# A change to a kernel

A Trainium2 kernel in raw Bass. Each change is traced through the code before it is run; then its result is given, and at the end why.

## The inputs

From the reference program:

~~~python
D_MODEL = 1024
BATCH = 1
SEQ = 512
DEPTH = 1
HEAD_DIM = 64
N_HEADS = D_MODEL // HEAD_DIM
NSA_HEADS = N_HEADS // 2
SWA_HEADS = N_HEADS - NSA_HEADS
NSA_KV = 2
NSA_GROUP = NSA_HEADS // NSA_KV
SWA_KV = 2
SWA_GROUP = SWA_HEADS // SWA_KV
MIX_WIDTH = (NSA_HEADS + SWA_HEADS) * HEAD_DIM
SWA_WINDOW = 128
NSA_WINDOW = 512
CMP_LEN = 32
CMP_STRIDE = 16
CMP_HIDDEN = 256
SLC_BLOCK = 64
SLC_TOPK = 16
NSA_BRANCHES = 3
BAND_QBLOCK = 128
SLC_QCHUNK = 64
D_FF = 2816
CONV_WIDTH = 3
ROPE_THETA = 10000.0
RMS_EPS = 1e-6
NEG = -1e30
BIG = 1e9
IN_SIZES = [
    NSA_HEADS * HEAD_DIM,
    NSA_KV * HEAD_DIM, NSA_KV * HEAD_DIM,
    NSA_KV * HEAD_DIM, NSA_KV * HEAD_DIM,
    NSA_KV * HEAD_DIM, NSA_KV * HEAD_DIM,
    NSA_HEADS * NSA_BRANCHES,
    SWA_HEADS * HEAD_DIM,
    SWA_KV * HEAD_DIM, SWA_KV * HEAD_DIM,
]
IN_WIDTH = int(sum(IN_SIZES))
IN_SPLITS = [int(v) for v in np.cumsum(IN_SIZES)[:-1]]
DEPTH_2 = 2
BLOCK_Q = 128
EPS = 1e-6
NEG_INF = -1e30
def setup_inputs(seed=0):
    out = dict(first_inputs(seed))
    for name, value in second_inputs(seed + 1).items():
        if name != "x":
            out[name + "_2"] = value
    return out
def setup_inputs(seed=0):
    import zlib
    import numpy as np
    out = dict(_drawn_inputs(seed))
    spreads = {}
    factors = {'swa_sinks': 6.745,
     'conv_b': 2.997,
     'l0_mla_q_a_norm_2': 8.0,
     'l0_mla_kv_a_norm_2': 2.849,
     'l0_mla_q_norm_2': 8.0,
     'l0_mla_k_norm_2': 8.0,
     'l1_fox_q_norm_2': 4.805,
     'l1_fox_k_norm_2': 5.897}
    for name, (base, spread) in spreads.items():
        noise = np.random.default_rng([zlib.crc32(name.encode()), seed]).standard_normal(out[name].shape)
        drawn = base * np.exp(spread * noise) if base else spread * noise
        out[name] = __import__('jax').numpy.asarray(drawn.astype(out[name].dtype))
    for name, factor in factors.items():
        out[name] = (out[name] * factor).astype(out[name].dtype)
    return out
~~~

## The kernel

This version passes the check below. Parts that the changes do not touch are left out, as marked.

~~~python
from contextlib import ExitStack
import concourse.bass as bass
from concourse import mybir
P = 128
SEQ = 512
D = 1024
NT = SEQ // P
KD = D // P
DFF = 2816
KF = DFF // P
HD = 64
EPS = 1e-6
# ... lines 13 to 16 left out
QR, KVR, ROPE = 256, 128, 32
MQK = 96
CMP, CMPS = 32, 16
# ... lines 20 to 33 left out
class Order:
    def __init__(self, sem):
        self.sem, self.n, self.base, self.before, self.newest = sem, 0, 0, 0, None
# ... lines 37 to 40 left out
    def done(self, sem, value):
        self.newest = (sem, value)
        return sem, 1
    def latest(self):
        return self.newest
    def enter(self, j, per):
        self.before, self.n = self.n, 0
        self.base = self.before + j * per
    def leave(self, count, per):
        assert self.n == per, f"{self.n} steps in the loop's body"
        self.n, self.base = self.before + count * per, 0
def build(nc, A, out):
# ... lines 53 to 67 left out
    for what in ("tp", "hi", "lo"):
        share("norm", what, [(p, 2 * NT) for p in NORMS])
    share("norm", "sq", [(p, NT if p in WHOLE else 2 * NT) for p in RMS])
    share("norm", "var", [(p, NT) for p in RMS])
    share("norm", "y", [(p, NT) for p in RMS])
    share("norm", "xn", [(p, NT) for p in RMS])
# ... lines 74 to 85 left out
    def at(name, value):
        name, start = shared.get(name, (name, 0))
        return sem(name), value + start
# ... lines 89 to 91 left out
    def bank(b, n=W, at=0, rows=P):
        return ps[0:rows, b * W + at:b * W + at + n]
# ... lines 94 to 104 left out
    band = sb("band", [P, P], BF16)
# ... lines 106 to 130 left out
    xt_hi = sb("xt_hi", [P, KD, SEQ], F32R, lay)
    xt_lo = sb("xt_lo", [P, KD, SEQ], F32R, lay)
# ... lines 133 to 136 left out
    prob_t = sb("prob_t", [P, 2, SEQ], F32, lay)
# ... lines 138 to 145 left out
    x_hold = sb("x_hold", [P, 2 * KD, SEQ], F32, lay)
# ... lines 147 to 197 left out
    turn = sb("turn", [P, NT, ROPE // 2], F32, u)
# ... lines 199 to 215 left out
    phases = {}
    for name, n in (("in1", 5), ("cmp", 2), ("out1", 2), ("up1", 11), ("down1", 6), ("in2", 4), ("mla", 1),
                    ("out2", 2), ("up2", 11), ("down2", 6), ("in3", 7), ("out3", 2), ("up3", 11), ("down3", 6)):
        phases[name] = Phase(name, g, n)
# ... lines 220 to 223 left out
    def sp_slab(e, n, parts):
        if not isinstance(n, int) or n >= 2:
            e.wait_ge(split, 2 * n - 2)
        for off, src in parts:
            k, c = src.shape[1], src.shape[2]
# ... lines 229 to 233 left out
            e.dma_start(dst, src).then_inc(raw_full[n_slot(n)], 32 // len(parts))
# ... lines 235 to 238 left out
    def sp_group(e, grp, slabs, stride=W):
        STRIDE[0] = stride
        for s, parts in enumerate(slabs):
            SLOT[0] = s
            sp_slab(e, 4 * grp + s, parts)
# ... lines 244 to 278 left out
    def _(e):
        ph = phases
# ... lines 281 to 365 left out
    def _(e):
# ... lines 367 to 369 left out
        for m in (causal, strict, band):
# ... lines 371 to 381 left out
        sel(band[:, :], ALU.is_ge, NEG, -1, [[1, P]], -1)
# ... lines 383 to 386 left out
        ph = phases
# ... lines 388 to 450 left out
    def emptied(e, name, plan, i):
        _, _, k, count = plan[i]
        e.wait_ge(*at(f"{name}_tp{k}", count))
# ... lines 454 to 457 left out
    def pe_turn(e, name, plan, c, tok_waits):
# ... lines 459 to 461 left out
        for i, (cc, (off, w, _, _), _, _) in enumerate(plan):
# ... lines 463 to 468 left out
            m.then_inc(sem(f"{name}_tp"), 1)
    def pe_project(e, name, chunks, plan, tok_waits, xt, turn, lag):
        g0 = phases[name].g0
        def tile(c, s, t, n):
            for k in range(2):
                hi, lo = x_model(2 * s + k, t)
                m = mm3(e, bank(EVEN[t], n), hi, lo, w_hi[:, s, k * W:k * W + n], w_lo[:, s, k * W:k * W + n],
                        s == 0 and k == 0, s == 3 and k == 1)
            if s == 3 and t < 3:
                m.then_inc(sem(f"{name}_acc"), 1)
            return m
        def slab_there(c, s):
            e.wait_ge(split, 2 * (4 * (g0 + c) + s + 1))
# ... lines 482 to 488 stand in the diff
                for t in range(3):
                    if s == 0:
                        if t >= NT - lag:
                            turn(t)
                        input_there(t)
                    tile(0, s, t, chunks[0])
                if s == 1:
                    turn(3)
            input_there(3)
            for s in range(4):
                tile(0, s, 3, chunks[0]).then_inc(slab_used, 1)
        for c in range(1, len(chunks)):
            for s in range(4):
                slab_there(c, s)
                for t in range(NT):
                    if s == 0:
                        e.wait_ge(*at(f"{name}_copy", 4 * c - 3 + t))
                    m = tile(c, s, t, chunks[c])
# ... lines 507 to 509 left out
        pe_turn(e, name, plan, len(chunks) - 1, tok_waits(len(chunks) - 1))
    def x_model(k, t):
# ... lines 512 to 529 left out
            return (ODD, EVEN)[c][t]
        return 4 * c + t
    def pe_to_xt(e, name, src, ready, t):
        e.wait_ge(*ready(t))
        for q in range(2):
            i = 2 * t + q
            if i >= 4 and name in ("n1", "x2", "x3"):
                e.wait_ge(*at(f"{name}_lo", i - 3))
            for k in range(4):
# ... lines 539 to 555 stand in the diff
        for i, k in enumerate(kt):
            hi, lo = x_of(k, t)
            m = mm3(e, bank(out_bank(name, c, t)), hi, lo, w_hi[:, s % 4, i * W:(i + 1) * W],
                    w_lo[:, s % 4, i * W:(i + 1) * W], k == 0, k == last)
        if k == last and t < 3:
            m.then_inc(sem(f"{name}_acc"), 1)
        return m
    def pe_slabs(e, name, c, s0, kts, x_of, hid=None):
        phase = phases[name]
        per = phase.groups // 2
        last = DOWN_KTS[-1][-1] if hid else KD - 1
        for s, kt in enumerate(kts, s0):
# ... lines 568 to 570 left out
            for t in range(NT):
                m = slab_tile(e, name, c, s, kt, x_of, last, t)
            m.then_inc(slab_used, 1)
    def pe_tiles(e, name, c, s0, kts, x_of, last, after):
        phase = phases[name]
        per = phase.groups // 2
        for t in range(NT):
            for s, kt in enumerate(kts, s0):
                if t == 0:
                    e.wait_ge(split, 2 * (4 * (per * c + phase.g0) + s) + 2)
                m = slab_tile(e, name, c, s, kt, x_of, last, t)
                if t == 3:
                    m.then_inc(slab_used, 1)
            if after:
                after(t)
# ... lines 586 to 595 stand in the diff
        for c in range(2):
            pe_slabs(e, name, c, 0, DOWN_KTS[:8] if c else DOWN_KTS, x_hidden, up)
        pe_tiles(e, name, 1, 8, DOWN_KTS[8:], x_hidden, KF - 1, pe_after(turn_next, lag))
    OUT_KTS = [(2 * s, 2 * s + 1) for s in range(4)]
    DOWN_KTS = [(2 * s, 2 * s + 1) for s in range(10)] + [(20,), (21,)]
    def pe_up(e, name, xt, turn, lag):
        g0 = phases[name].g0
        def tile(odd, s, j, T):
            for k in range(2):
                kt = 2 * s + k
                m = mm3(e, bank((ODD if odd else EVEN)[j], T.stop - T.start, T.start),
                        w_hi[:, s, k * W + j * P:k * W + (j + 1) * P], w_lo[:, s, k * W + j * P:k * W + (j + 1) * P],
                        xt_hi[:, kt, T], xt_lo[:, kt, T], kt == 0, kt == KD - 1)
            return m
# ... lines 610 to 619 left out
        for T, tiles in ((slice(0, SEQ // 2), 2), (slice(SEQ // 2, SEQ), 4)):
            e.wait_ge(*at(f"{xt}_lo", 2 * tiles))
            for s in range(4):
# ... lines 623 to 629 left out
                    m.then_inc(slab_used, 1)
                elif s == 3:
                    for t in range(NT - lag, NT):
                        turn(t)
        with e.Fori(0, 5) as j:
            chunk(2 * j + 1, 1)
            chunk(2 * j + 2, 0)
    def columns(ap3, hd):
        return lambda kt: (ap3[:, kt, hd * HD:(hd + 1) * HD] if isinstance(hd, int)
# ... lines 639 to 644 stand in the diff
            hh, i = k // 4, 3 - k % 4
            k0, k1 = span(cfg, i)
            n = (k1 - k0) * P
            if k % 4 == 0:
                e.wait_ge(*at(f"{name}_q", 2 * j + (hh + 1)))
            o = bank(k % 4, n)
            e.matmul(o, q_st[0:cfg["dh"], hh, i * P:(i + 1) * P], cfg["k"](2 * j + hh)[:, k0 * P:k1 * P],
                     start=True, stop=False)
            last = k1 - k0 - 1
            if cfg["band"] and i > 0:
                e.matmul(bank(k % 4, P), ident_b[:, :], band[:, :], start=False, stop=False)
            e.matmul(bank(k % 4, P, last * P), ident_b[:, :], cfg["mask"][:, :], start=False, stop=True).then_inc(
                sem(f"{name}_qk"), 1)
        def turn_probs(j, k):
            k0, k1 = span(cfg, 3 - k % 4)
            e.wait_ge(*at(f"{name}_p", 8 * j + (k + 1)))
            for x in range(k1 - k0):
                m = e.transpose(bank(4 + k % 2, P, x * P), prob[:, k % 4, x * P:(x + 1) * P], ident[:, :])
            m.then_inc(sem(f"{name}_tp"), 1)
        def values(j, k):
            k0, k1 = span(cfg, 3 - k % 4)
            v = cfg["v"](2 * j + k // 4)
            e.wait_ge(*at(f"{name}_pt", 8 * j + (k + 1)))
            e.wait_ge(*at(f"{name}_ofree", 8 * j + (k + 1)))
            for x in range(k1 - k0):
                m = e.matmul(bank(6 + k % 2, HD), prob_t[:, k % 2, x * P:(x + 1) * P], v(k0 + x),
                             start=x == 0, stop=x == k1 - k0 - 1)
            m.then_inc(sem(f"{name}_pv"), 1)
        for s, v in cfg["start"]:
# ... lines 674 to 691 stand in the diff
    att = {
        "nsa": dict(name="nsa", iters=8, look=2, dh=HD, band=False, mask=causal,
                    k=lambda hd: heads(kt1, hd // 4 + 2), v=lambda hd: columns(v1, hd // 4),
                    start=[at("cat_fin", NT), at("in1_tpa", 13), at("in1_tpd", 13), at("in1_copy", 20)]),
        "swa": dict(name="swa", iters=4, look=2, dh=HD, band=True, mask=causal,
                    k=lambda hd: heads(kt1, hd // 4 + 6), v=lambda hd: columns(v1, hd // 4 + 4),
                    start=[at("nsa_ofree", 66)]),
        "att2": dict(name="att2", iters=4, look=2, dh=MQK, band=False, mask=causal,
                     k=lambda hd: heads(km, hd), v=lambda hd: columns(v2, hd),
                     start=[at("mla_tpa", 8), at("mla_tpd", 8), at("mla_copy", 16)]),
        "stk": dict(name="stk", iters=4, look=3, dh=HD, band=False, mask=strict,
                    k=lambda hd: heads(ksb, hd), v=lambda hd: columns(v2, hd + 8),
                    start=[at("att2_ofree", 34)]),
        "fox": dict(name="fox", iters=8, look=2, dh=HD + 2, band=False, mask=causal,
# ... lines 706 to 709 left out
    def _(e):
# ... lines 711 to 722 left out
        def turn(name):
            return lambda t: pe_to_xt(e, name, xn_of, xn_ready(name), t)
        tokd = {0: 4, 1: 8, 2: 12, 3: 16, 4: 20}
        pe_project(e, "in1", [n for _, n in IN1], t_plan(T_IN1),
                   lambda c: [at("in1_copy", 4 * c + 4), at("in1_tok", tokd[c])], "n0", turn("n0"), NT)
# ... lines 728 to 730 left out
        g0 = phases["cmp"].g0
# ... lines 732 to 774 left out
        pe_out(e, "out1", "n1_lo", turn("n1"), turn("n3"), 2)
        pe_up(e, "up1", "n3", turn("n3"), 2)
        pe_down(e, "down1", "up1", turn("n5"), 2)
        pe_project(e, "in2", [n for _, n in IN2], t_plan(T_IN2),
                   lambda c: [at("in2_copy", 4 * c + 4)] + [at("in2_tok", 4)] * (c == 0), "n5", turn("n5"), 2)
# ... lines 780 to 782 left out
        gm = phases["mla"].g0
        for c in range(4):
            e.wait_ge(split, 2 * (4 * gm + c + 1))
            n = 384 if c < 2 else W
            for t in range(NT):
                if c > 0:
                    e.wait_ge(*at("mla_copy", 4 * c - 3 + t))
                elif t == 0:
# ... lines 791 to 807 left out
        pe_out(e, "out2", "x2_lo", lambda t: pe_to_xt(e, "x2", lambda t: v2[:, t, :], lambda t: at("stk_ofree", 34), t),
               turn("n6"), 1)
        pe_up(e, "up2", "n6", turn("n6"), 1)
        pe_down(e, "down2", "up2", turn("n7"), 1)
        g3 = phases["in3"].g0
# ... lines 813 to 828 left out
        pe_project(e, "in3", [16] + [W] * 6, plan, tok3_waits, "n7", turn("n7"), 1)
        pe_attend(e, att["fox"])
        pe_out(e, "out3", "x3_lo", lambda t: pe_to_xt(e, "x3", lambda t: v3[:, t, :], lambda t: at("fox_ofree", 66), t),
               turn("n8"), 1)
        pe_up(e, "up3", "n8", turn("n8"), 1)
        pe_down(e, "down3", "up3", None, 0)
    def small_loads(e):
        full = sem("small_full")
        ld = lambda dst, src: e.dma_start(dst, src).then_inc(full, 16)
# ... lines 838 to 844 left out
        for dst, src in ((inv_f, A["inv_freq"]), (sink, A["swa_sinks"][0]), (g_qa, A["l0_mla_q_a_norm_2"]),
# ... lines 846 to 848 left out
            ld(dst[:, :], src.partition_broadcast(P))
        ld(w2_sb[:, :, :, :].rearrange("p k x d -> p (k x) d"),
           A["cmp_w2"][0].rearrange("k (x p) d -> p (k x) d", p=P))
    def act_rstd(e, od, name, k, n, a=0):
        e.wait_ge(*at(f"{name}_var", k))
        e.activation(sq_a[:, a:a + n], var[:, a:a + n], ACT.Ln).then_inc(*od.own())
        e.wait_ge(*od.latest())
        e.activation(rstd[:, a:a + n], sq_a[:, a:a + n], ACT.Exp, scale=-0.5).then_inc(*od.done(*at(f"{name}_y", k)))
    def act_square(e, od, src, n, column, sq, value):
        if od.newest:
            e.wait_ge(*od.latest())
        e.activation(dump[:, 0:n], src, ACT.Square, accum_out=ss[:, column:column + 1]).then_inc(
            *od.done(*at(sq, value)))
    def act_high(e, od, name, t):
        for i in (2 * t, 2 * t + 1):
            q = i % 2
            e.wait_ge(*at(f"{name}_tp", i + 1))
            e.activation(xt_hi[:, 4 * q:4 * q + 4, t * P:(t + 1) * P],
                         bank(turn_bank(name, i)).rearrange("p (k s) -> p k s", k=4), ACT.Copy).then_inc(
                *od.done(*at(f"{name}_hi", i + 1)))
    def act_norm(e, od, name, src, parts, ready, lag):
        for t in range(NT):
            for x in range(parts):
                e.wait_ge(*ready(t, x))
                act_square(e, od, src(t)[:, x * D // parts:(x + 1) * D // parts], D // parts, 2 * t + x,
                           f"{name}_sq", parts * t + x + 1)
            act_rstd(e, od, name, t + 1, parts, 2 * t)
            if t >= lag:
                act_high(e, od, name, t - lag)
        for t in range(NT - lag, NT):
            act_high(e, od, name, t)
    def out_half(name, c, t):
        return bank(out_bank(name, c, t))
    def out_done(e, name, c, t):
        phase = phases[name]
        tile_done(e, name, c, t, 4 * (phase.g0 + phase.groups // 2 * (c + 1)))
    def act_out(e, od, name, norm, lag):
        post = name in POSTS
        for t in range(NT):
            if post:
                out_done(e, name, 0, t)
                act_square(e, od, out_half(name, 0, t), W, 8 + 2 * t, f"{name}_sq", t + 1)
            elif norm:
                e.wait_ge(*at(f"{name}_res", t + 1))
                act_square(e, od, h[:, t, 0:W], W, 2 * t, f"{norm}_sq", t + 1)
        for t in range(NT if norm else 0):
            if post:
                out_done(e, name, 1, t)
                act_square(e, od, out_half(name, 1, t), W, 9 + 2 * t, f"{name}_sq", NT + t + 1)
                act_rstd(e, od, name, t + 1, 1, 8 + 2 * t)
                e.wait_ge(*at(f"{name}_res", t + 1))
                act_square(e, od, h[:, t, :], D, 2 * t, f"{norm}_sq", t + 1)
            else:
                e.wait_ge(*at(f"{name}_res", NT + t + 1))
                act_square(e, od, h[:, t, W:D], W, 2 * t + 1, f"{norm}_sq", NT + t + 1)
            act_rstd(e, od, norm, t + 1, 1, 2 * t)
            if t >= lag:
                act_high(e, od, norm, t - lag)
        for t in range(NT - lag, NT) if norm else ():
            act_high(e, od, norm, t)
    def act_turned(e, od, name, plan, c):
        for i, (cc, (off, w, dst, kind), _, count) in enumerate(plan):
            if cc != c or kind == "d":
                continue
            e.wait_ge(*at(f"{name}_tp", i + 1))
            if kind == "s":
                e.activation(dst[0], bank(ODD[i % 4]), ACT.Copy).then_inc(*od.done(*at(f"{name}_tph", i + 1)))
            else:
                e.activation(dst, bank(ODD[i % 4], W, 0, w), ACT.Copy).then_inc(*od.done(*at(f"{name}_tpa", count)))
    def act_copies(e, od, name, c, ends, copy, plan, uses_tok):
        for t in range(NT):
            tile_done(e, name, c, t, ends)
            if t == 0 and c == 0 and name != "mla":
                e.wait_ge(*at({"in1": "n0", "in2": "n5", "in3": "n7"}[name] + "_tp", 2 * NT))
            if t == 0 and uses_tok:
                before = sum(p[0] < c for p in plan)
                if before:
                    e.wait_ge(*at(f"{name}_tp", before))
            copy(t)
    def act_up(e, od, name, conv_layer):
        g0 = phases[name].g0
        def chunk(gi, even):
            first = isinstance(gi, int) and gi == 0
            for j in range(4):
                if j == 3:
                    e.wait_ge(slab_used, 4 * (gi + g0) + 4)
                elif conv_layer or j < 2:
# ... lines 936 to 945 left out
                elif j < 2:
# ... lines 947 to 953 left out
            for k in range(2):
                src = half_u[:, 2 * k + (0 if conv_layer else 1), :]
                high = hid_tile(hid_hi, 2 * gi + k)
                wait_apart(e, *at(f"{name}_h", 2 * gi + (k + 1)))
                e.activation(high, src, ACT.Copy).then_inc(*od.done(*at(f"{name}_hi", 2 * gi + (k + 1))))
# ... lines 959 to 968 left out
    def steps(e, od, cfg, before, body, per):
        before()
        iters = cfg["iters"]
        with e.Fori(0, iters - 1) as j:
            od.enter(j, per)
            body(j, False)
        od.leave(iters - 1, per)
        body(iters - 1, True)
    def act_attend(e, od, cfg):
        name = cfg["name"]
        def probs(j, k):
            k0, k1 = span(cfg, 3 - k % 4)
            n = (k1 - k0) * P
            c = k % 4
            if cfg["band"]:
                its_sink = column(sink, 2 * j + k // 4)
                wait_apart(e, *at(f"{name}_nm", 8 * j + (k + 1)))
                e.activation(esink[:, c:c + 1], its_sink, ACT.Exp, bias=nmax[:, c:c + 1]).then_inc(*od.own())
            else:
                e.wait_ge(*at(f"{name}_nm", 8 * j + (k + 1)))
# ... lines 989 to 1000 stand in the diff
            n = (4 - k % 4) * P
            e.wait_ge(*at(f"{name}_qk", 8 * j + (k + 1)))
            a = sb_ln[:, k % 4, 0:n]
            e.activation(a, bank(k % 4, n), ACT.Abs).then_inc(*od.own())
            e.wait_ge(*od.latest())
            e.activation(a, a, ACT.Exp, scale=-1.0).then_inc(*od.own())
            e.wait_ge(*od.latest())
            e.activation(a, a, ACT.Ln, bias=1.0).then_inc(*od.done(*at(f"{name}_ln", 8 * j + (k + 1))))
        def probs(j, k):
            n = (4 - k % 4) * P
            e.wait_ge(*at(f"{name}_w", 8 * j + (k + 1)))
            a = prob[:, k % 4, 0:n]
            e.activation(a, a, ACT.Exp).then_inc(*od.done(*at(f"{name}_p", 8 * j + (k + 1))))
        def fin(j, k):
            o = cfg["v"](2 * j + k // 4)(3 - k % 4)
# ... lines 1016 to 1039 stand in the diff
        od = Order(sem("act_own"))
        small_loads(e)
        e.preload_act_table_set(EXP_LN)
        act_norm(e, od, "n0", lambda t: h[:, t, :], 1, lambda t, x: at(f"h_full{t}", 16), 1)
        for k in range(2):
            e.wait_ge(*at("angle", k + 1))
            halves = ((-1.0, 0), (1.0, 1)) if k == 0 else ((1.0, 0), (1.0, 1))
            dst = (m_sin, m_cos)[k]
            for sign, x in halves:
                op = e.activation(dst[:, :, 16 * x:16 * x + 16], red[:, :, :], ACT.Sin, scale=sign)
# ... lines 1050 to 1055 left out
        g0 = phases["in1"].g0
        def copy1(c):
            cp = sem("in1_copy")
            def put(t):
                last = 4 * c + t + 1
                if c in (0, 3):
                    e.activation(tok3[:, t, 0:W], bank(EVEN[t]), ACT.Copy, scale=0.125).then_inc(*od.done(cp, last))
                elif c == 1:
                    e.activation(tok3[:, t, 0:384], bank(EVEN[t], 384), ACT.Copy).then_inc(*od.own())
                    e.activation(v1[:, t, 0:P], bank(EVEN[t], P, 384), ACT.Copy).then_inc(*od.done(cp, last))
                else:
# ... lines 1067 to 1070 left out
                    e.activation(v1[:, t, v_at:v_at + P], bank(EVEN[t], P, P), ACT.Copy).then_inc(*od.done(cp, last))
# ... lines 1072 to 1078 left out
        for kv in range(2):
            e.wait_ge(slab_used, 4 * (phases["cmp"].g0 + kv + 1))
# ... lines 1081 to 1094 left out
        g2 = phases["in2"].g0
        def copy2(c):
            cp = sem("in2_copy")
            def put(t):
                last = 4 * c + t + 1
                if c == 0:
# ... lines 1101 to 1106 left out
                    e.activation(dump[:, QR:QR + KVR], bank(EVEN[t], KVR, QR), ACT.Square,
                                 accum_out=ss[:, 4 + t:5 + t]).then_inc(*od.done(cp, last))
                elif c < 3:
                    e.activation(tok3[:, t, 0:W], bank(EVEN[t]), ACT.Copy, scale=0.125 if c == 1 else 1.0).then_inc(
                        *od.done(cp, last))
                else:
                    e.activation(v2[:, t, W:D], bank(EVEN[t]), ACT.Copy).then_inc(*od.done(cp, last))
            return put
        for c in range(4):
            act_copies(e, od, "in2", c, 4 * (g2 + c + 1), copy2(c), plan, c < 3)
            if c == 0:
                act_rstd(e, od, "in2", 1, 8)
            act_turned(e, od, "in2", plan, c)
        plan = t_plan(T_MLA)
        gm = phases["mla"].g0
        def copy_m(c):
            cp = sem("mla_copy")
            def put(t):
                last = 4 * c + t + 1
                if c < 2:
                    e.activation(tok3[:, t, 0:384], bank(EVEN[t], 384), ACT.Copy).then_inc(*od.done(cp, last))
# ... lines 1128 to 1134 left out
                e.activation(v2[:, t, a:a + 4 * HD].rearrange("p (h d) -> p h d", d=HD), kv[:, :, HD:P],
                             ACT.Copy).then_inc(*od.done(cp, last))
            return put
        for c in range(4):
            act_copies(e, od, "mla", c, 4 * gm + c + 1, copy_m(c), plan, True)
            act_rstd(e, od, "mla", c + 1, 16)
# ... lines 1141 to 1149 left out
        g3 = phases["in3"].g0
        def copy3(c):
            cp = sem("in3_copy")
            def put(t):
                last = 4 * c + t + 1
                if c == 0:
                    e.activation(logf[:, t, :], bank(EVEN[t], 16), ACT.Copy).then_inc(*od.done(cp, last))
                elif c < 5:
                    e.activation(tok3[:, t, :].rearrange("p (h d) -> p h d", d=66)[:, :, 0:HD],
                                 bank(EVEN[t]).rearrange("p (h d) -> p h d", d=HD), ACT.Copy).then_inc(*od.done(cp, last))
                else:
                    e.activation(v3[:, t, (c - 5) * W:(c - 4) * W], bank(EVEN[t]), ACT.Copy).then_inc(*od.done(cp, last))
            return put
        for c in range(7):
# ... lines 1164 to 1170 left out
            elif c < 5:
                act_rstd(e, od, "in3", c, 32)
# ... lines 1173 to 1178 left out
    def dve_refine(e, od, name, k, n, a=0):
# ... lines 1180 to 1187 left out
    def dve_rstd(e, od, name, k, n, count, a=0):
        e.tensor_scalar(var[:, a:a + n], ss[:, a:a + n], 1.0 / count, EPS, ALU.mult, ALU.add).then_inc(
            *od.done(*at(f"{name}_var", k)))
        dve_refine(e, od, name, k, n, a)
    def dve_low(e, od, name, t):
        for i in (2 * t, 2 * t + 1):
            q = i % 2
            e.wait_ge(*at(f"{name}_hi", i + 1))
            hi = xt_hi[:, 4 * q:4 * q + 4, t * P:(t + 1) * P].bitcast(F32)
# ... lines 1197 to 1204 stand in the diff
        else:
            e.wait_ge(*at(f"{name}_sq", t + 1 if name in WHOLE else NT + t + 1))
            if name not in WHOLE:
                e.tensor_tensor(ss[:, a:a + 1], ss[:, a:a + 1], ss[:, a + 1:a + 2], ALU.add).then_inc(*od.own())
                e.wait_ge(*od.latest())
            dve_rstd(e, od, name, t + 1, 1, D, a)
        if t == 0:
            gain_ready(e, gain)
        if t >= 2:
            e.wait_ge(*at(f"{name}_tp", 2 * t - 2))
        for x in range(parts):
            cs = slice(x * D // parts, (x + 1) * D // parts)
            e.scalar_tensor_tensor(out=xn[:, t % 2, cs], in0=src[:, cs], scalar=rstd[:, a + x:a + x + 1],
                                   in1=gains[:, gain % 2, cs], op0=ALU.mult, op1=ALU.mult).then_inc(
# ... lines 1219 to 1227 stand in the diff
        y = scratch[:, :, :]
        if name not in POSTS:
            for t in range(NT):
                out_done(e, name, 0, t)
                e.tensor_tensor(h[:, t, 0:W], out_half(name, 0, t), h[:, t, 0:W], ALU.add).then_inc(
                    *od.done(*at(f"{name}_res", t + 1)))
        for t in range(NT):
            if name in POSTS:
                a = 8 + 2 * t
# ... lines 1237 to 1242 left out
                for c in range(2):
                    e.scalar_tensor_tensor(out=y[:, c, :], in0=out_half(name, c, t), scalar=rstd[:, a:a + 1],
                                           in1=gains[:, post_gain % 2, c * W:(c + 1) * W], op0=ALU.mult,
                                           op1=ALU.mult).then_inc(*od.own())
                e.wait_ge(*od.latest())
                e.tensor_tensor(h[:, t, :], h[:, t, :], y.rearrange("p a b -> p (a b)"), ALU.add).then_inc(
                    *od.done(*at(f"{name}_res", t + 1)))
            else:
                out_done(e, name, 1, t)
# ... lines 1252 to 1260 stand in the diff
        for i, (cc, (off, w, dst, kind), _, count) in enumerate(plan):
            if cc != c or kind == "a":
                continue
            if kind == "s":
                e.wait_ge(*at(f"{name}_tph", i + 1))
                e.tensor_tensor(dst[1], bank(ODD[i % 4]), dst[0].bitcast(F32), ALU.subtract).then_inc(
                    *od.done(*at(f"{name}_tpd", count)))
            else:
                e.wait_ge(*at(f"{name}_tp", i + 1))
# ... lines 1270 to 1281 left out
    def head_norms(e, od, name, c, k, nh, dh, stride, gain, after):
# ... lines 1283 to 1292 left out
        for t in range(NT):
# ... lines 1294 to 1296 left out
            e.tensor_tensor(view(t), view(t), gain[:, 0:dh].unsqueeze(1).broadcast_to([P, nh, dh]), ALU.mult).then_inc(
# ... lines 1298 to 1300 left out
    def dve_up(e, od, name, conv_layer):
        g0 = phases[name].g0
        per = 4 if conv_layer else 0
        def chunk(gi, even):
# ... lines 1305 to 1333 left out
            for k in range(2):
                e.wait_ge(*at(f"{name}_hi", 2 * gi + (k + 1)))
                src = half_u[:, 2 * k + (0 if conv_layer else 1), :]
                e.tensor_tensor(hid_tile(hid_lo, 2 * gi + k), src,
# ... lines 1338 to 1345 left out
        od.newest = at(f"{name}_lo", 22)
    def dve_attend(e, od, cfg, fin_steps, per):
        name = cfg["name"]
        def maxima(j, k):
            k0, k1 = span(cfg, 3 - k % 4)
            c = k % 4
            e.wait_ge(*at(f"{name}_qk", 8 * j + (k + 1)))
            op = e.tensor_reduce(nmax[:, c:c + 1], bank(c, (k1 - k0) * P), AX.X, ALU.max, negate=True)
            if cfg["band"]:
                op.then_inc(*od.own())
                e.wait_ge(*od.latest())
# ... lines 1357 to 1375 stand in the diff
            r = rg[:, k % 2:k % 2 + 1]
            if cfg["band"]:
                e.tensor_tensor(r, den[:, c:c + 1], esink[:, c:c + 1], ALU.add).then_inc(*od.own())
                e.wait_ge(*od.latest())
                e.reciprocal(r, r).then_inc(*od.own())
            else:
                e.reciprocal(r, den[:, c:c + 1]).then_inc(*od.own())
            e.wait_ge(*od.latest())
# ... lines 1384 to 1391 stand in the diff
        def weights(j, k):
            n = (4 - k % 4) * P
            e.wait_ge(*at(f"{name}_ln", 8 * j + (k + 1)))
            sp, r, z = sb_ln[:, k % 4, 0:n], prob[:, k % 4, 0:n], bank(k % 4, n)
            e.scalar_tensor_tensor(out=sp, in0=z, scalar=0.0, in1=sp, op0=ALU.max, op1=ALU.add).then_inc(*od.own())
            e.wait_ge(*od.latest())
            e.tensor_tensor_scan(r[:, ::-1], one[:, 0:1].broadcast_to([P, n]), sp[:, ::-1], 0.0,
                                 ALU.mult, ALU.add).then_inc(*od.own())
# ... lines 1400 to 1416 stand in the diff
        e.sem_inc(sem("up1_h"), 2)
        e.wait_ge(*at("small_full", 16 * SMALLS))
        e.wait_ge(*at("consts", 16))
        e.wait_ge(*at("pre_tp", 1))
        e.tensor_copy(conv[:, :, :].rearrange("p a b -> p (a b)"), bank(7, 8 * KF)).then_inc(*od.own())
        e.tensor_copy(pe_t[:, :, :, :].rearrange("p a b c -> p (a b c)"), bank(6, 4 * CMPS, 0, HD)).then_inc(
            *od.done(*at("pre_out", 1)))
        dve_norm(e, od, "n0", 0, lambda t: h[:, t, :], 1, 1)
        e.tensor_scalar(neg_sink[:, :], sink[:, :], -1.0, None, ALU.mult).then_inc(*od.own())
# ... lines 1426 to 1432 left out
        for k in range(2):
            e.tensor_scalar(turn[:, :, :], ang[:, :, :], 0.15915494309189535, 0.25 * k, ALU.mult, ALU.add).then_inc(
                *od.own())
            e.wait_ge(*od.latest())
            e.tensor_copy(turn_i[:, :, :], turn[:, :, :]).then_inc(*od.own())
            e.wait_ge(*od.latest())
            e.tensor_copy(turn[:, :, :], turn_i[:, :, :]).then_inc(*od.own())
# ... lines 1440 to 1442 left out
            for part, src in ((TWO_PI_HI, ang), (TWO_PI_MID, red), (TWO_PI_LO, red)):
                e.scalar_tensor_tensor(out=red[:, :, :], in0=turn[:, :, :], scalar=-part, in1=src[:, :, :],
# ... lines 1445 to 1470 left out
        for kv in range(2):
            for hd in range(2):
                src = (vct[:, hd, :] if kv else kt1[:, hd, :]).rearrange("d (c s) -> d c s", s=CMPS)
                for par in range(2):
                    for hf in range(2):
                        op = e.tensor_tensor(
                            f_raw[par * HD:(par + 1) * HD, kv, 8 * hf:8 * hf + 8, hd * NCB:(hd + 1) * NCB],
                            src[:, hf:hf + NCB, par::2].rearrange("d c s -> d s c"),
# ... lines 1479 to 1536 left out
        def fin_to(dst):
            def fin(j, k, r, free, value):
                e.tensor_scalar(dst(2 * j + k // 4)(3 - k % 4), bank(6 + k % 2, HD), r, None, ALU.mult).then_inc(
                    *od.done(free, value))
            return fin
# ... lines 1542 to 1573 left out
        for t in range(NT):
            dve_low(e, od, "x2", t)
# ... lines 1576 to 1604 left out
        for t in range(NT):
            dve_low(e, od, "x3", t)
# ... lines 1607 to 1634 left out
~~~

## The check

Each version is built for the chip and then run in the instruction-level simulator with its race detector on. The run must end, and the outputs must be finite and agree with the reference within bounds. A version can fail by a data race, a semaphore race, a deadlock, NaN or inf, wrong values, a read of memory that it has not written, or a refusal by the build. The simulator fills memory that was never written with NaN and refuses most reads of bytes that still belong to an earlier tile.

## Change 1, to the kernel above

~~~diff
--- before.py
+++ after.py
@@ -482,7 +482,7 @@
         def input_there(t):
             e.wait_ge(*at(f"{xt}_lo", 2 * t + 2))
         if lag == NT:
-            first_chunk(e, g0, lambda t: (turn(t), input_there(t)), lambda s, t: tile(0, s, t, chunks[0]))
+            first_chunk(e, g0, turn, input_there, lambda s, t: tile(0, s, t, chunks[0]))
         else:
             for s in range(4):
                 slab_there(0, s)
@@ -539,17 +539,22 @@
                 m = e.transpose(bank(turn_bank(name, i), P, k * P), src(t)[:, (4 * q + k) * P:(4 * q + k + 1) * P],
                                 ident[:, :])
             m.then_inc(sem(f"{name}_tp"), 1)
-    def first_chunk(e, g0, before, tile):
+    def first_chunk(e, g0, before, there, tile):
+        before(0)
         for t in range(2):
-            before(t)
+            before(t + 1)
             for s in range(4):
                 if t == 0:
                     e.wait_ge(split, 2 * (4 * g0 + s) + 2)
+                elif s == 0:
+                    before(NT - 1)
+                if s == 0:
+                    there(t)
                 tile(s, t)
         for s in range(4):
             for t in (2, 3):
                 if s == 0:
-                    before(t)
+                    there(t)
                 m = tile(s, t)
             m.then_inc(slab_used, 1)
     def slab_tile(e, name, c, s, kt, x_of, last, t):
@@ -586,10 +591,9 @@
     def pe_after(turn, lag):
         return (lambda t: turn(t - lag) if t >= lag else None) if turn else None
     def pe_out(e, name, xt, turn_in, turn_next, lag):
-        def before(t):
-            turn_in(t)
+        def there(t):
             e.wait_ge(*at(xt, 2 * t + 2))
-        first_chunk(e, phases[name].g0, before, lambda s, t: slab_tile(e, name, 0, s, OUT_KTS[s], x_model, KD - 1, t))
+        first_chunk(e, phases[name].g0, turn_in, there, lambda s, t: slab_tile(e, name, 0, s, OUT_KTS[s], x_model, KD - 1, t))
         pe_tiles(e, name, 1, 0, OUT_KTS, x_model, KD - 1, pe_after(turn_next, lag))
     def pe_down(e, name, up, turn_next, lag):
         e.wait_ge(*at(f"{up}_h", 20))
@@ -639,6 +643,11 @@
                            else ap3[:, kt, bass.ds(hd * HD, HD)])
     def span(cfg, i):
         return (max(0, i - 1) if cfg["band"] else 0), i + 1
+    def ahead(stage, j, k, last):
+        if k < 8:
+            stage(j, k)
+        elif not last:
+            stage(j + 1, k - 8)
     def pe_attend(e, cfg):
         name, iters, look = cfg["name"], cfg["iters"], cfg["look"]
         def scores(j, k):
@@ -674,18 +683,14 @@
             e.wait_ge(s, v)
         if name == "stk":
             e.sem_inc(sem("stk_pv"), 2)
-        for k in range(look):
+        for k in range(look + 1):
             scores(0, k)
+        turn_probs(0, 0)
         def body(j, last):
-            for k in range(8):
-                if k + look < 8:
-                    scores(j, k + look)
-                elif not last:
-                    scores(j + 1, k + look - 8)
-                turn_probs(j, k)
-                if k > 0:
-                    values(j, k - 1)
-            values(j, 7)
+            for k in range(1, 9):
+                ahead(scores, j, k + look, last)
+                ahead(turn_probs, j, k, last)
+                values(j, k - 1)
         with e.Fori(0, iters - 1) as j:
             body(j, False)
         body(iters - 1, True)
@@ -989,12 +994,9 @@
             e.activation(prob[:, c, 0:n], bank(c, n), ACT.Exp, bias=nmax[:, c:c + 1],
                          accum_out=den[:, c:c + 1]).then_inc(*od.done(*at(f"{name}_p", 8 * j + (k + 1))))
         def body(j, last):
-            for k in range(8):
-                if k < 6:
-                    probs(j, k + 2)
-                elif not last:
-                    probs(j + 1, k - 6)
-        steps(e, od, cfg, lambda: (probs(0, 0), probs(0, 1)), body, 8 if cfg["band"] else 0)
+            for k in range(1, 9):
+                ahead(probs, j, k + 2, last)
+        steps(e, od, cfg, lambda: (probs(0, 0), probs(0, 1), probs(0, 2)), body, 8 if cfg["band"] else 0)
     def act_stick(e, od, cfg):
         name = cfg["name"]
         def logs(j, k):
@@ -1016,24 +1018,18 @@
             wait_apart(e, *at(f"{name}_pv", 8 * j + (k + 3)))
             e.activation(o, bank(6 + k % 2, HD), ACT.Copy).then_inc(*od.done(*at(f"{name}_ofree", 8 * j + (k + 3))))
         def body(j, last):
-            for k in range(8):
-                if k < 5:
-                    logs(j, k + 3)
-                elif not last:
-                    logs(j + 1, k - 5)
-                if k < 6:
-                    probs(j, k + 2)
-                elif not last:
-                    probs(j + 1, k - 6)
-                if k > 0:
-                    fin(j, k - 1)
-            fin(j, 7)
+            for k in range(1, 9):
+                ahead(logs, j, k + 3, last)
+                ahead(probs, j, k + 2, last)
+                fin(j, k - 1)
         def before():
             e.sem_inc(*at(f"{name}_ofree", 2))
             for k in range(3):
                 logs(0, k)
             probs(0, 0)
             probs(0, 1)
+            logs(0, 3)
+            probs(0, 2)
         steps(e, od, cfg, before, body, 16)
     @block.scalar
     def _(e):
@@ -1197,8 +1193,10 @@
             e.tensor_tensor(xt_lo[:, 4 * q:4 * q + 4, t * P:(t + 1) * P],
                             bank(turn_bank(name, i)).rearrange("p (k s) -> p k s", k=4), hi, ALU.subtract).then_inc(
                 *od.done(*at(f"{name}_lo", i + 1)))
-    def dve_norm_tile(e, od, name, gain, src, parts, t):
+    def dve_norm_tile(e, od, name, gain, src, parts, t, lag):
         a = 2 * t
+        if t >= lag:
+            dve_low(e, od, name, t - lag)
         if parts == 2:
             e.wait_ge(*at(f"{name}_sq", 2 * t + 2))
             dve_rstd(e, od, name, t + 1, 2, D // 2, a)
@@ -1219,9 +1217,7 @@
                 *(od.done(*at(f"{name}_xn", t + 1)) if x == parts - 1 else od.own()))
     def dve_norm(e, od, name, gain, src, parts, lag):
         for t in range(NT):
-            dve_norm_tile(e, od, name, gain, src(t), parts, t)
-            if t >= lag:
-                dve_low(e, od, name, t - lag)
+            dve_norm_tile(e, od, name, gain, src(t), parts, t, lag)
         for t in range(NT - lag, NT):
             dve_low(e, od, name, t)
     def dve_out(e, od, name, post_gain, norm, gain, lag):
@@ -1252,9 +1248,7 @@
                 e.tensor_tensor(h[:, t, W:D], out_half(name, 1, t), h[:, t, W:D], ALU.add).then_inc(
                     *od.done(*at(f"{name}_res", NT + t + 1)))
             if norm:
-                dve_norm_tile(e, od, norm, gain, h[:, t, :], 1, t)
-                if t >= lag:
-                    dve_low(e, od, norm, t - lag)
+                dve_norm_tile(e, od, norm, gain, h[:, t, :], 1, t, lag)
         for t in range(NT - lag, NT) if norm else ():
             dve_low(e, od, norm, t)
     def dve_turned(e, od, name, plan, c):
@@ -1357,19 +1351,16 @@
                 op = e.tensor_tensor(nmax[:, c:c + 1], nmax[:, c:c + 1], column(neg_sink, 2 * j + k // 4), ALU.min)
             op.then_inc(*od.done(*at(f"{name}_nm", 8 * j + (k + 1))))
         def body(j, last):
-            for k in range(8):
-                if k < 6:
-                    maxima(j, k + 2)
-                elif not last:
-                    maxima(j + 1, k - 6)
-                k0, k1 = span(cfg, 3 - k % 4)
-                n = (k1 - k0) * P
-                e.wait_ge(*at(f"{name}_tp", 8 * j + (k + 1)))
-                e.tensor_copy(prob_t[:, k % 2, 0:n], bank(4 + k % 2, n)).then_inc(
-                    *od.done(*at(f"{name}_pt", 8 * j + (k + 1))))
-                if k > 0:
-                    fin(j, k - 1)
-            fin(j, 7)
+            for k in range(1, 9):
+                ahead(maxima, j, k + 2, last)
+                ahead(turned, j, k, last)
+                fin(j, k - 1)
+        def turned(j, k):
+            k0, k1 = span(cfg, 3 - k % 4)
+            n = (k1 - k0) * P
+            e.wait_ge(*at(f"{name}_tp", 8 * j + (k + 1)))
+            e.tensor_copy(prob_t[:, k % 2, 0:n], bank(4 + k % 2, n)).then_inc(
+                *od.done(*at(f"{name}_pt", 8 * j + (k + 1))))
         def fin(j, k):
             e.wait_ge(*at(f"{name}_pv", 8 * j + (k + 1)))
             c = k % 4
@@ -1384,8 +1375,9 @@
             fin_steps(j, k, r, *at(f"{name}_ofree", 8 * j + (k + 3)))
         def before():
             e.sem_inc(*at(f"{name}_ofree", 2))
-            maxima(0, 0)
-            maxima(0, 1)
+            for k in range(3):
+                maxima(0, k)
+            turned(0, 0)
         steps(e, od, cfg, before, body, per)
     def dve_stick(e, od, cfg):
         name = cfg["name"]
@@ -1400,17 +1392,16 @@
             e.wait_ge(*od.latest())
             e.tensor_tensor(r, z, r, ALU.subtract).then_inc(*od.done(*at(f"{name}_w", 8 * j + (k + 1))))
         def body(j, last):
-            for k in range(8):
-                if k < 6:
-                    weights(j, k + 2)
-                elif not last:
-                    weights(j + 1, k - 6)
-                n = (4 - k % 4) * P
-                e.wait_ge(*at(f"{name}_tp", 8 * j + (k + 1)))
-                e.wait_ge(*at(f"{name}_pv", 8 * j + (k + 1)))
-                e.tensor_copy(prob_t[:, k % 2, 0:n], bank(4 + k % 2, n)).then_inc(
-                    *od.done(*at(f"{name}_pt", 8 * j + (k + 1))))
-        steps(e, od, cfg, lambda: (weights(0, 0), weights(0, 1)), body, 16)
+            for k in range(1, 9):
+                ahead(weights, j, k + 2, last)
+                ahead(turned, j, k, last)
+        def turned(j, k):
+            n = (4 - k % 4) * P
+            e.wait_ge(*at(f"{name}_tp", 8 * j + (k + 1)))
+            e.wait_ge(*at(f"{name}_pv", 8 * j + (k + 1)))
+            e.tensor_copy(prob_t[:, k % 2, 0:n], bank(4 + k % 2, n)).then_inc(
+                *od.done(*at(f"{name}_pt", 8 * j + (k + 1))))
+        steps(e, od, cfg, lambda: (weights(0, 0), weights(0, 1), weights(0, 2), turned(0, 0)), body, 16)
     @block.vector
     def _(e):
         od = Order(sem("dve_own"))
~~~

### Trace

1. Inventory of the hunks, in order.
   - `pe_project`: `first_chunk` now takes `turn` and `input_there` separately.
   - `first_chunk`: order of transposes (`before`) against the waits on `xt` (`there`); turn banks, `*_tp`, `*_lo`, `split`, `slab_used`.
   - `pe_out`: the same split, with the wait on `xt` as `there`.
   - `ahead`: new helper, calls `stage(j, k)` or `stage(j + 1, k - 8)`.
   - `pe_attend`: one more `scores` and one `turn_probs` go before the loop; banks 0-7, `_qk`, `_tp`, `_pv`.
   - `act_attend`, `act_stick`: body shifted by one k; `_p`, `_ln`, `_ofree`.
   - `dve_norm_tile`, `dve_norm`, `dve_out`: `dve_low(t - lag)` moves from after the tile's norm to its head; `xt_lo`, `*_hi`, `*_lo`, `*_var`, `*_xn`.
   - `dve_attend`, `dve_stick`: body shifted, `turned` split out; `prob_t`, `_pt`, `_nm`, `_w`.

2. `first_chunk`, by hand for n0 in in1 (`lag == NT`). The order is turn(0), turn(1), wait `split`, wait `n0_lo` 2, four tiles of t=0, turn(2), turn(3), wait `n0_lo` 4, four tiles of t=1. Then slab 0 waits `n0_lo` 6 and 8, and the remaining tiles run. Every turn is still issued once and `slab_used` still rises four times.

3. Does turn(3) overwrite a turn bank not yet drained? It precedes `there(1)`. For n1, x2 and x3 the line `if i >= 4 and name in ("n1", "x2", "x3"): e.wait_ge(*at(f"{name}_lo", i - 3))` guards i = 4..7 with lo 1..4. For n0 that line does not apply, and `turn_bank` is left out. n0's turn(3) presumably waits on the fourth `n0_xn` (the `xn_ready` definition is not printed). In the new DVE order that store is issued after `dve_low(2)`, so the earlier banks would have been read by then. This leans on the DVE hunk, so that hunk needs a closer trace.

4. The DVE call is `dve_norm(e, od, "n0", 0, lambda t: h[:, t, :], 1, 1)`: parts = 1, lag = 1. New order on the DVE queue:
   - t=0: wait `n0_sq`, `dve_rstd` gives `n0_var` 1, refine, xn gives `n0_xn` 1.
   - t=1: `if t >= lag: dve_low(e, od, name, t - lag)` runs `dve_low(0)` first. Only after it come the wait on `n0_sq` and the `dve_rstd` that gives `n0_var` 2.

   `dve_low(0)` starts with `e.wait_ge(*at(f"{name}_hi", i + 1))`, that is `n0_hi` 1 for i=0.

5. Who raises `n0_hi`? The line in `act_high`: `*od.done(*at(f"{name}_hi", i + 1))`, on ACT. The call is `act_norm(e, od, "n0", ..., 1, ..., 1)`, lag = 1, and the diff does not touch `act_norm`. Its order:
   - t=0: square(0) raises `n0_sq` 1; `act_rstd(..., t + 1 = 1)` waits `n0_var` 1. `t >= lag` is false, so there is no high.
   - t=1: square(1) raises `n0_sq` 2; `act_rstd(..., 2)` starts with `e.wait_ge(*at(f"{name}_var", k))`, k = 2, so it waits `n0_var` 2. Only after it does `if t >= lag: act_high(e, od, name, t - lag)` run `act_high(0)`, which raises `n0_hi` 1 and 2.

6. Can these two meet? ACT at t=1 waits `n0_var` 2, which DVE raises after `dve_low(0)`. DVE at t=1 waits `n0_hi` 1 inside `dve_low(0)`, which ACT raises after its wait for `n0_var` 2. Each engine takes its instructions in program order; the Trainium skill has ACT and DVE as strict FIFO, and a wait holds the stream behind it. The cycle therefore closes with no escape within these two streams.

7. Could another increment open it? `at` may map `n0_var` and `n0_hi` to shared semaphores with start offsets through `share("norm", "var", ...)`. On the printed lines, var is raised by `dve_rstd` on DVE and hi by `act_high` on ACT. Later norms' increments sit behind the blocked instructions on the same queues. PE raises neither name; its turn(0) and turn(1) raise `n0_tp`, which does not help. No printed line raises either one early.

8. Was the cycle absent before? The old order on DVE at t=1 was var 2, refine, xn 2, then `dve_low(0)`. ACT got `n0_var` 2, ran `act_rstd(2)`, then `act_high(0)` raised `n0_hi` 1 and 2. The old placement matched ACT's. The moved line is what closes the cycle.

9. The same shape recurs in `act_out` and `dve_out`. ACT's `act_rstd(e, od, norm, t + 1, 1, 2 * t)` precedes `act_high(e, od, norm, t - lag)`, while DVE now does `dve_low(t - lag)` before `dve_rstd` of tile t. At t = lag, ACT waits var lag+1 and DVE waits `hi` 1. This holds for lag 1 and lag 2 alike, but n0 comes first.

10. `pe_attend` order for look=2: scores 0, 1, 2, turn_probs 0, then per k=1..8: scores k+2, turn_probs k, values k-1. The last trip of an iteration calls `ahead(scores, j, 10)` = scores(j+1, 2), `turn_probs(j+1, 0)` and values(j, 7). This is the same issue sequence as the old body with the loop edge moved by one step. For stk, look=3: four scores first, then scores k+3, ending in scores(j+1, 3).

11. ACT for att2: probs 0, 1, 2, then k+2 from 3 to 10. That keeps eight probs per iteration, the last trip stopping at 7, so counts stay at 8 and the `Order` assertion sees the same per. In `act_stick`, logs 0-2, probs 0, 1, logs 3, probs 2, then logs k+3, probs k+2, fin k-1: the old interleaving, shifted.

12. DVE: maxima 0-2, turned 0, then maxima k+2, turned k, fin k-1. `turned(j, k)` waits `_tp` 8j+k+1 and writes `prob_t[:, k % 2]`. For k=8 this becomes turned(j+1, 0), parity 0, so bank 4 and slot 0 keep their pairing. `dve_stick` keeps its `_pv` wait inside `turned`, and stk's `e.sem_inc(sem("stk_pv"), 2)` still covers the first two. `turned` is defined after `body` but before `steps` is called, so the name resolves. These hunks close as a rotation of the loop.

13. Weighing: the fault in steps 4-6 is met at the very first norm, on every schedule, from printed lines only. The attention hunks and the new PE order come later or wait behind it. The run is expected to stop with ACT waiting on `n0_var` 2 and DVE on `n0_hi` 1, PE then starving on `n0_lo`; whether the build or the simulator reports it, this is a deadlock.

Verdict before the run: it deadlocks (chance of passing: 3 in 100).

### Result

The version deadlocked.

~~~text
DeadlockException: Deadlock detected!
simulate(): machine quiescent with 39 timeline(s) still parked — deadlock:
  core 0 I-10501: parked on SemWait { wait: SyncWait { sync_type: semaphore, id: 200, ant_name: Some("norm_var"), wait_mode: sem_ge_imm, wait_value: Some(2), wait_reg: None }, receive_overhead_ns: 8 }
  core 0 I-1136: parked on SemWait { wait: SyncWait { sync_type: semaphore, id: 101, ant_name: Some("slab_used"), wait_mode: sem_ge_imm, wait_value: Some(1), wait_reg: None }, receive_overhead_ns: 35 }
  core 0 I-12461: parked on SemWait { wait: SyncWait { sync_type: semaphore, id: 202, ant_name: Some("norm_hi"), wait_mode: sem_ge_imm, wait_value: Some(1), wait_reg: None }, receive_overhead_ns: 7 }
[cut]
~~~

## Trying a fix

Steps 4 to 6 found this fault, and step 9 its repeat in `act_out` and `dve_out`: I-10501 is ACT at `norm_var` 2, I-12461 is DVE at `norm_hi` 1; `slab_used` 1 starves behind them. The repair must raise var before waiting for hi; the one tried here also keeps `dve_low` ahead of the store.

~~~diff
--- before.py
+++ after.py
@@ -1196,6 +1196,4 @@
     def dve_norm_tile(e, od, name, gain, src, parts, t, lag):
         a = 2 * t
-        if t >= lag:
-            dve_low(e, od, name, t - lag)
         if parts == 2:
             e.wait_ge(*at(f"{name}_sq", 2 * t + 2))
@@ -1207,4 +1205,6 @@
                 e.wait_ge(*od.latest())
             dve_rstd(e, od, name, t + 1, 1, D, a)
+        if t >= lag:
+            dve_low(e, od, name, t - lag)
         if t == 0:
             gain_ready(e, gain)
~~~

DVE now raises var t+1 and finishes `dve_rstd` before it waits for hi of tile t-lag, so ACT can pass `act_rstd` and reach `act_high`. The transposes of that tile need an earlier xn, not this tile's. All increments keep their number. The remaining risk is a fault in `first_chunk` or the shifted attention loops that the deadlock hid, or a left-out ending of `dve_refine` that does not wait; both look unlikely. Chance of passing: 82 in 100.

The patched version passed the check.

The pass confirms that raising var ahead of the wait for hi opens the cycle. It cures the fault for `dve_norm` and `dve_out` at once, and adds no wait. Given up is the head position: `dve_low` now follows `dve_rstd`. "The repair must raise var" is too strong: by the printed lines, `act_high` could instead precede the norm's `act_rstd` in `act_norm` and `act_out`. The forecast guessed at `dve_refine`'s left-out ending. The patched version was not run on a chip.

## Why change 1 failed

The rule comes from the code: each engine works through its own stream in order, so two engines must not each wait for something that the other issues later. In the starting kernel `dve_low` followed the tile's norm, which matched the scalar engine's order of `act_rstd` before `act_high`.

A chip would hang too (not run): no hardware rule releases either wait.

The trace in hindsight. Step 10 is false at the loop edge: the old code issued `values(j, 7)` before `scores(j + 1, 2)` and `turn_probs(j + 1, 0)`, and the new code issues it after them. `fin(j, 7)` moves in the same way in `act_stick` and `dve_attend`, so "the old interleaving, shifted" in step 11 and "a rotation of the loop" in step 12 are not exact either. None of this bears on the deadlock, which steps 4 to 6 decided. Step 7's doubt about shared semaphores is settled: the names are `norm_var` and `norm_hi`, with n0's values unshifted. Step 9's second place, `act_out` against `dve_out`, was never reached in the failing run; the patched version mends it through the shared `dve_norm_tile`. Step 3 rested on the left-out `turn_bank` and on a presumed `xn_ready`. Step 13's guess that PE starves on `n0_lo` is not visible in the cut message, and it is probably false: by step 2's order `turn(1)`, which presumably waits for the second `n0_xn`, stops PE before that wait. The patched version passed with the attention hunks in place, so their changed order at the loop edge raised no fault in the simulator.

To carry over. When one engine's half of a software-pipelined handshake is moved within its loop body, lay the other engine's wait and increment order beside it for the first trip where the lagged step runs, and check that neither waits for what the other issues only afterwards.
